# A change to a kernel

A Trainium2 kernel in raw Bass. Each change is traced through the code before it is run; then its result is given, and at the end why.

## The inputs

From the reference program:

~~~python
D_MODEL = 1024
BATCH = 1
SEQ = 256
DEPTH = 1
DEC_BATCH = 8
DEC_SEQ = 1
PAST_LEN = 1024
PAGE_SIZE = 128
N_HEADS_A = 8
HEAD_DIM_A = 64
MOBA_BLOCK = 256
MOBA_TOPK = 3
N_HEADS_B = 4
HEAD_DIM_B = 64
V_DIM_B = 2 * HEAD_DIM_B
WIDTH_A = N_HEADS_A * HEAD_DIM_A
WIDTH_B = N_HEADS_B * 2 * HEAD_DIM_B
D_IN = 3 * WIDTH_A + 3 * WIDTH_B + 2 * D_MODEL
D_FF = 2816
N_MOD = 9
Q_BLOCK = 128
RMS_EPS = 1e-6
kernel_name = "hybrid_moba_diffattn_macaron_step"
~~~

The reference program's inputs, by name, type and shape:

~~~text
x_prompt: float32 [1, 256, 1024]
x_sample: float32 [8, 1, 1024]
cache_k_moba: float32 [1, 80, 128, 8, 64]
cache_v_moba: float32 [1, 80, 128, 8, 64]
cache_k_diff: float32 [1, 80, 128, 4, 128]
cache_v_diff: float32 [1, 80, 128, 4, 128]
page_table: int32 [8, 8]
c_prompt: float32 [1, 1024]
c_sample: float32 [8, 1024]
w_ada: float32 [1, 1024, 9216]
b_ada: float32 [1, 9216]
norm_ffn1: float32 [1, 1024]
ffn1_w_gate: float32 [1, 1024, 2816]
ffn1_w_up: float32 [1, 1024, 2816]
ffn1_w_down: float32 [1, 2816, 1024]
norm_mix: float32 [1, 1024]
w_in: float32 [1, 1024, 5120]
qn_moba: float32 [1, 64]
kn_moba: float32 [1, 64]
qn_diff: float32 [1, 64]
kn_diff: float32 [1, 64]
lambda_q1: float32 [1, 64]
lambda_k1: float32 [1, 64]
lambda_q2: float32 [1, 64]
lambda_k2: float32 [1, 64]
subln_diff: float32 [1, 128]
w_branch_moba: float32 [1, 512, 1024]
w_branch_diff: float32 [1, 512, 1024]
w_out: float32 [1, 1024, 1024]
norm_ffn2: float32 [1, 1024]
ffn2_w_gate: float32 [1, 1024, 2816]
ffn2_w_up: float32 [1, 1024, 2816]
ffn2_w_down: float32 [1, 2816, 1024]
~~~

## The kernel

This version passes the check below. Parts that the changes do not touch are left out, as marked.

~~~python
from contextlib import ExitStack
import numpy as np
import concourse.bass as bass
from concourse import mybir
F32 = mybir.dt.float32
F32R = mybir.dt.float32r
I32 = mybir.dt.int32
ALU = mybir.AluOpType
ACT = mybir.ActivationFunctionType
AX = mybir.AxisListType
P = 128
D = 1024
KC = D // P
TP = 256
TS = 8
T = TP + TS
FF = 2816
FC = FF // P
NPAIR = FC // 2
NMOD = 9
PAST = 1024
PAGE = 128
NPG = PAST // PAGE
NPHYS = 80
EPS = 1e-6
LAM_INIT = 0.2
UNIT = 2048
SLOTS = 4
ADAC = NMOD * D // 512
KVS = 2
RW = 152
BIG = 1e30
W_FF1, W_DN1 = 0, 22
W_QKV, W_GATE, W_BR, W_OUT = 34, 46, 54, 58
W_FF2, W_DN2 = 62, 84
ADA_PRO = 4
def stream_plan():
    plan = []
    ada = lambda c: [("ada", c, 0), ("ada", c, 1)]
    for c in range(ADA_PRO):
        plan += ada(c)
    for i in range(NPAIR):
        plan += [("w", W_FF1 + 2 * i)] + ada(ADA_PRO + i) + [("w", W_FF1 + 2 * i + 1)]
    for i in range(2):
        plan += [("w", W_DN1 + 6 * i + u) for u in range(6)] + ada(ADA_PRO + NPAIR + i)
    plan += [("w", W_QKV + u) for u in range(6)] + ada(ADAC - 1)
    plan += [("w", n) for n in range(W_QKV + 6, W_DN2 + 12)]
    return plan
PLAN = stream_plan()
POS = {key: i for i, key in enumerate(PLAN)}
def slot_of(key):
    return POS[key] % SLOTS
def landed(key):
    return 16 * (POS[key] // SLOTS + 1)
CW = {}
def _columns():
    at = 0
    for name, w in (("ident", 128), ("blockdiag", 128), ("ones", 128), ("half", 2), ("sel9", 9), ("sel8", 8),
                    ("negslope", 1), ("pageslope", 8), ("coef1", 1), ("coeflam", 1), ("rowA", 1), ("tri", 16),
                    ("dist", 384), ("distrow", 128), ("maskA", 512), ("maskB", 512)):
        CW[name] = (at, w)
        at += w
    return at
NCONST = _columns()
def slope_of_row(j):
    return 2.0 ** -(j + 1) if j < 8 else 2.0 ** (-2.0 * ((j - 8) // 2 + 1))
def constants():
    c = np.zeros((P, NCONST), np.float32)
    def put(name, a):
        c[:, CW[name][0]:CW[name][0] + CW[name][1]] = a
    p = np.arange(P)
    put("ident", np.eye(P))
    put("blockdiag", p[:, None] // 64 == p[None] // 64)
    put("ones", 1.0)
    put("half", np.stack([p < 64, p >= 64], 1))
    put("sel9", (p[:, None] % 32) == np.arange(9)[None])
    put("sel8", (p[:, None] // 16) == np.arange(8)[None])
    slope = np.array([slope_of_row(r % 16) for r in p])
    put("negslope", -slope[:, None])
    put("pageslope", slope[:, None] * 128.0 * np.arange(8)[None])
    isb1 = ((p % 16) >= 8) & (p % 2 == 1)
    put("coef1", (~isb1)[:, None])
    put("coeflam", isb1[:, None])
    put("rowA", ((p % 16) < 8)[:, None])
    n = np.arange(4)
    put("tri", np.broadcast_to((n[None, :] < n[:, None]).reshape(1, 16), (P, 16)))
    k = np.arange(256)
# ... lines 88 to 97 left out
class Chain:
    def __init__(self, eng, sem):
        self.eng, self.sem, self.base, self.n = eng, sem, 0, 0
    def link(self, ins):
        ins.then_inc(self.sem, 1)
        self.n += 1
        self.eng.wait_ge(self.sem, self.base + self.n)
    def enter(self, i, first, per):
        self.base, self.n, self.per = self.n + (i - first) * per, 0, per
        self.at = self.base
    def leave(self, before, count):
        assert self.n == self.per
        self.base, self.n = 0, before + count * self.per
def build(nc, A, O):
    ctx = ExitStack()
    with ctx:
        at = [((nc.sbuf_base + 31) // 32) * 32]
        end = nc.sbuf_usable_end
        def place(name, shape, dt=F32, where=None):
            size = int(np.prod(shape[1:])) * 4
            where = where if where is not None else at
            h = nc.alloc_sbuf_tensor_at(name, shape, dt, offset=where[0])
            where[0] = (where[0] + size + 31) // 32 * 32
            assert where[0] <= end, (name, where[0], end)
            return h
        def sem(name):
            return ctx.enter_context(nc.semaphore(name))
# ... lines 125 to 153 left out
        kv = [[place(f"kv{a}{s}", [P, 4, 512], where=r) for s in range(KVS)] for a in "AB"]
        qT = place("qT", [P, KC, T], where=r)
        kT = place("kT", [P, KC, T], where=r)
        vtok = place("vtok", [P, 2, D], where=r)
        vtoks = place("vtoks", [TS, D], where=r)
        gT = place("gT", [P, 2 * KC, T], where=r)
        stat = place("stat", [P, 64], where=r)
        sall = place("sall", [P, NPG, RW], where=r)
        area = r[0]
        r = [area]
        vT = place("vT", [P, 2, T], where=r)
        kst = place("kst", [P, 2, 256], where=r)
        ksts = place("ksts", [TS, 256], where=r)
        sqb = place("sqb", [P, 2, T], where=r)
        r = [area]
        kTs = [[place(f"kTs{a}{s}", [P, 512], where=r) for s in range(2)] for a in "AB"]
        r = [area]
        prob = place("prob", [P, PAST], where=r)
        b0 = place("b0", [P, P], where=r)
        ecur = place("ecur", [P, P], where=r)
# ... lines 174 to 177 left out
        om = place("om", [P, 2, 512], where=r)
        r = [pts_at]
        pts = [place(f"pts{h}", [P, 384], where=r) for h in range(2)]
        qblk = place("qblk", [P, P], where=r)
        ncur = place("ncur", [P, 1], where=r)
        ev0 = place("ev0", [P, P], where=r)
        r = [area]
        osq = place("osq", [P, 4, T], where=r)
        bank = ctx.enter_context(nc.psum_tensor("bank", [P, 8, 512], F32))
        def C(name, lo=0, hi=None):
            a, w = CW[name]
            return const[:, a + lo:a + (w if hi is None else hi)]
        ident = C("ident")
# ... lines 191 to 203 left out
        s_lamsum, s_lamexp = sem("lambda_sums"), sem("lambda_exp")
        s_proj, s_nsum, s_nvar, s_nrstd, s_qk = sem("proj_out"), sem("head_squares_summed"), sem("head_variance"), sem("head_rstd"), sem("qk_ready")
        s_turn, s_tok, s_rowout = sem("kv_turned"), sem("kv_tokens_ready"), sem("kv_rows_stored")
        s_qblk, s_kTp = sem("q_blocks_ready"), [sem(f"k_turned{a}") for a in "AB"]
        s_kv = [[sem(f"kv_landed{a}{s}") for s in range(KVS)] for a in "AB"]
        s_kTs, s_kS = [sem(f"k_turned_ready{a}") for a in "AB"], [sem(f"k_scored{a}") for a in "AB"]
        s_red = sem("scores_ready")
        s_sig, s_sigend = sem("gate_out"), sem("last_gates_ready")
        s_ecur, s_cur = sem("current_products"), sem("current_scores")
        s_lT, s_logit, s_prob, s_pscaled, s_diag = sem("scores_turned"), sem("logits_ready"), sem("probs_ready"), sem("probs_scaled"), sem("diag_ready")
        s_dps, s_dcur = sem("current_weights_psum"), sem("current_weights_ready")
        s_pT, s_pTs = sem("probs_turned"), sem("probs_turned_ready")
        s_pv, s_pvd, s_om, s_ext = sem("v_used"), sem("sample_out"), sem("sample_masked"), sem("sample_extracted")
# ... lines 217 to 222 left out
        s_vch, s_ach = sem("vector_steps"), sem("scalar_steps")
# ... lines 224 to 227 left out
        def km(w):
            return w[0].rearrange("(k p) n -> p k n", p=P)
        def ff_block(w, i):
            return km(w)[:, :, bass.ds(i * 256, 256)]
        def fixed_block(n):
# ... lines 233 to 245 left out
            return km(A["w_out"])[:, :, c:c + 256], KC, 256
        def half_view(tensor, key, t):
            n = key[1]
            nk, w = (KC, 256) if W_FF1 <= n < W_DN1 or W_FF2 <= n < W_DN2 else fixed_block(n)[1:]
            return tensor[:, 0:nk * w].rearrange("p (k n) -> p k n", k=nk)[:, :, t * w // 2:(t + 1) * w // 2]
        def half_done(n, t):
            return 2 * n + t + 1
        CACHE_K = (A["cache_k_moba"][0].rearrange("n t h d -> n t (h d)"), A["cache_k_diff"][0].rearrange("n t h d -> n t (h d)"))
        CACHE_V = (A["cache_v_moba"][0].rearrange("n t h d -> n t (h d)"), A["cache_v_diff"][0].rearrange("n t h d -> n t (h d)"))
        def load_half(eng, ab, cache, s, half, use):
            for q in range(4):
                g = 4 * half + q
                page = eng.value_load(A["page_table"][s:s + 1, g:g + 1], min_val=0, max_val=NPHYS - 1)
                eng.dma_start(kv[ab][use % KVS][:, q, :], cache[bass.ds(page, 1)].rearrange("a t d -> (a t) d")).then_inc(s_kv[ab][use % KVS], 16)
        def kv_landed(use):
            return 64 * (use // KVS + 1)
        def kv_load(eng, ab, use):
            s, half = divmod(use % 16, 2)
            prev = use - KVS
            if 0 <= prev < 16:
                eng.wait_ge(s_kTs[ab], 4 * prev + 4)
            elif prev >= 16:
                eng.wait_ge(s_pv, 2 * (prev - 16) + ab + 1)
            load_half(eng, ab, (CACHE_K if use < 16 else CACHE_V)[ab], s, half, use)
        def turned_page(eng, ab, s, g, copy):
            eng.wait_ge(s_kTp[ab], NPG * s + g + 1)
            if NPG * s + g >= 2:
                eng.wait_ge(s_kS[ab], NPG * s + g - 1)
            copy(kTs[ab][g % 2][:, :], bank[:, 2 + 2 * (g % 2) + ab, :]).then_inc(s_kTs[ab], 1)
        def gate(eng, s, func):
            eng.wait_ge(s_gemm, half_done(W_GATE + s, 1))
            b = 2 if s == 7 else 0
            nc.scalar.activation(gT[:, 2 * s:2 * s + 2, :], bank[:, b:b + 2, 0:T], func).then_inc(s_sig, 1)
        @block.sync
        def _(sp):
            def slot_free(key, shift=0):
                if POS[key] < SLOTS:
                    return
                prev = PLAN[POS[key] - SLOTS]
                if prev[0] == "ada":
                    sp.wait_ge(s_ada, prev[1] + 1 + shift)
                else:
                    sp.wait_ge(s_lo, half_done(prev[1], 1) + 2 * shift)
            def load_ada(c, half, key, shift=0):
                slot_free(key, shift)
                src = A["w_ada"][0].rearrange("(k p) n -> p k n", p=P)[:, 4 * half:4 * half + 4, bass.ds(c * 512, 512)]
                s = slot_of(key)
                sp.dma_start(raw[s][:, :].rearrange("p (k n) -> p k n", k=4), src).then_inc(s_raw[s], 16)
            def load_w(n):
                src, nk, w = fixed_block(n)
                slot_free(("w", n))
                s = slot_of(("w", n))
                sp.dma_start(raw[s][:, 0:nk * w].rearrange("p (k n) -> p k n", k=nk), src).then_inc(s_raw[s], 16)
            def load_ff(w, i, key, shift=0):
                slot_free(key, shift)
                s = slot_of(key)
                sp.dma_start(raw[s][:, :].rearrange("p (k n) -> p k n", k=KC), ff_block(w, i)).then_inc(s_raw[s], 16)
# ... lines 303 to 305 left out
            def ff1_step(i, first, rate):
                d = i - first if rate else 0
                load_ff(gate_w[0], i, ("w", W_FF1 + 2 * first), 2 * d)
                load_ada(ADA_PRO + i, 0, ("ada", ADA_PRO + first, 0), d)
                load_ada(ADA_PRO + i, 1, ("ada", ADA_PRO + first, 1), d)
                load_ff(up_w[0], i, ("w", W_FF1 + 2 * first + 1), 2 * d)
# ... lines 312 to 341 left out
            def ff2_pair(i, key_pair, d):
                load_ff(gate_w[1], i, ("w", W_FF2 + 2 * key_pair), 2 * d)
                load_ff(up_w[1], i, ("w", W_FF2 + 2 * key_pair + 1), 2 * d)
# ... lines 345 to 384 left out
        def _(a):
# ... lines 386 to 389 left out
            def hi(n, t, key=None, d=0):
                key = key or ("w", n)
                s = slot_of(key)
                a.wait_ge(s_raw[s], landed(key) + 16 * d)
                if not (isinstance(n, int) and n < 2):
                    recut = isinstance(n, int) and n in (W_BR, W_BR + 1, W_OUT, W_OUT + 1)
                    a.wait_ge(s_gemm, half_done(n, 1 if recut else t) - 4)
                nc.scalar.activation(half_view(whi[key[1] % 2], key, t), half_view(raw[s], key, t), ACT.Copy).then_inc(s_hi, 1)
            def ada_row(c):
                a.wait_ge(s_ada, c + 1)
                if not (isinstance(c, int) and c == 0):
                    a.wait_ge(s_sel, c)
                nc.scalar.activation(adarow[:, :], bank[:, 4, :], ACT.Copy).then_inc(s_adarow, 1)
            def squares(cb, ready, count):
                a.wait_ge(ready, count)
                nc.scalar.activation(work[:, 2 * cb:2 * cb + 2, :], x[:, 2 * cb:2 * cb + 2, :], ACT.Square).then_inc(s_sq, 1)
            def root(ap, ready, count, done):
                a.wait_ge(ready, count)
                nc.scalar.activation(ap, ap, ACT.Sqrt).then_inc(done, 1)
            def norm_hi(t):
                sh = 3 * t * KC
                for c in range(KC):
                    a.wait_ge(s_h, KC * t + c + 1)
                    nc.scalar.activation(hhi[:, c, 0:TP], work[:, c, 0:TP], ACT.Identity, bias=mod[:, sh + c, 0:1]).then_inc(s_hhi, 1)
            def silu(i, base, pairs):
                a.wait_ge(s_gemm, half_done(base + 2 * i, 1))
                if not (isinstance(i, int) and i + pairs == 0):
                    a.wait_ge(s_act, pairs + i)
                nc.scalar.activation(sil[:, :, :], bank[:, 0:2, 0:T], ACT.Silu).then_inc(s_sil, 1)
            def act_hi(i, pairs):
                a.wait_ge(s_act, pairs + i + 1)
                nc.scalar.activation(ahi[:, bass.ds(2 * i, 2), :], act[:, :, :], ACT.Copy).then_inc(s_ahi, 1)
            def ff_turn(i, base, pairs, key_i, d, ada):
                k = lambda u: ("w", base + 2 * key_i + u)
                hi(base + 2 * i + 1, 1, k(1), d)
                silu(i, base, pairs)
                if ada:
                    ada_row(ADA_PRO + i)
                hi(base + 2 * i + 2, 0, k(2), d)
                hi(base + 2 * i + 2, 1, k(2), d)
                hi(base + 2 * i + 3, 0, k(3), d)
                act_hi(i, pairs)
# ... lines 432 to 450 left out
            def y_out(cb):
                a.wait_ge(s_yT, cb + 1)
                nc.scalar.activation(yst[:, :, cb * 256:cb * 256 + 256], bank[:, 4, :].rearrange("p (a n) -> p a n", a=2), ACT.Copy).then_inc(s_ys, 1)
                nc.scalar.activation(ysts[:, cb * 256:cb * 256 + 256], bank[0:TS, 5, 0:256], ACT.Copy).then_inc(s_ys, 1)
            def down(first, ada):
                for m in range(3, 27 if ada else 24):
                    if ada and m == 17:
                        ada_row(ADA_PRO + NPAIR)
                    if not ada and m in (14, 20):
                        y_out((m - 14) // 6)
                    if ada and m in (11, 17, 23):
                        squares((m - 11) // 6, s_xup, (m - 11) // 6 + 1)
                    hi(first + m // 2, m % 2)
# ... lines 464 to 469 left out
            for u in range(12):
# ... lines 471 to 489 left out
                else:
                    if toks:
                        a.wait_ge(s_turn, toks)
                    nc.scalar.activation(vT[:, :, :], src, ACT.Copy).then_inc(s_proj, 1)
                if kind > 0:
                    toks += 1
            for s in range(TS):
# ... lines 497 to 499 left out
                elif s <= 6:
                    gate(a, s - 1, ACT.Sigmoid)
                for g in range(NPG):
                    turned_page(a, 0, s, g, lambda out, in_: nc.scalar.activation(out, in_, ACT.Copy))
                if s < 6:
                    hi(W_GATE + s + 1, 1)
                    hi(W_GATE + s + 2, 0)
# ... lines 507 to 513 left out
            gate(a, 7, ACT.Copy)
            a.wait_ge(s_logit, 1)
            nc.scalar.activation(prob[:, :], prob[:, :], ACT.Exp, bias=stat[:, 3:4], accum_out=stat[:, 4:5])
            nc.scalar.activation(stat[:, 5:6], ncur[:, :], ACT.Exp, bias=stat[:, 3:4]).then_inc(s_prob, 1)
            def prompt_exp(c):
                for h in range(2):
                    a.wait_ge(s_plog, 2 * c + h + 1)
                    o = 16 * h + 16
                    nc.scalar.activation(plog[h][:, 0:128], plog[h][:, 0:128], ACT.Exp, bias=stat[:, o + 3:o + 4], accum_out=stat[:, o + 5:o + 6])
                    nc.scalar.activation(plog[h][:, 128:384], plog[h][:, 128:384], ACT.Exp, bias=stat[:, o + 4:o + 5],
                                         accum_out=stat[:, o + 6:o + 7]).then_inc(s_pexp, 1)
            a.wait_ge(s_pT, 1)
            nc.scalar.activation(sall[:, :, 0:P], bank[:, 6:8, :].rearrange("p a (g r) -> p (a g) r", g=4), ACT.Copy).then_inc(s_pTs, 1)
            a.wait_ge(s_dps, 1)
            nc.scalar.activation(dcur[:, 0:P], bank[0:TS, 3, 0:P], ACT.Copy).then_inc(s_dcur, 1)
            npp = 0
            prompt_exp(0)
            for c in range(KC):
                for h in range(2 if c < 4 else 1):
                    npp += 1
                    a.wait_ge(s_ppT, npp)
                    if c:
                        a.wait_ge(s_po, c)
                    nc.scalar.activation(pts[h][:, :], bank[:, 6 + h, 0:384], ACT.Copy).then_inc(s_pps, 1)
                if c + 1 < KC:
                    prompt_exp(c + 1)
                a.wait_ge(s_po, c + 1)
                nc.scalar.activation(work[:, c, 0:TP], bank[:, 2, 0:TP], ACT.Copy).then_inc(s_pout, 1)
            a.wait_ge(s_samp, 1)
            a.wait_ge(s_pout, KC)
            nc.scalar.activation(osq[:, :, :], work[:, 4:8, :], ACT.Square).then_inc(s_osq, 1)
            nc.scalar.activation(hhi[:, 0:4, :], work[:, 0:4, :], ACT.Copy).then_inc(s_ohi, 1)
            nc.scalar.activation(gT[:, 12:16, :], gT[:, 12:16, :], ACT.Sigmoid).then_inc(s_sigend, 1)
            root(osq[:, :, :], s_ovar, 1, s_orstd)
            a.wait_ge(s_o, 1)
            nc.scalar.activation(hhi[:, 4:8, :], work[:, 4:8, :], ACT.Copy).then_inc(s_ohi, 1)
            for m in range(4, 10):
                hi(W_BR + m // 2, m % 2)
            a.wait_ge(s_mix, 1)
            nc.scalar.activation(ahi[:, 0:4, :], gT[:, 0:4, :], ACT.Copy).then_inc(s_ahi, 1)
            hi(W_OUT + 1, 0)
            hi(W_OUT + 1, 1)
            a.wait_ge(s_mix, 2)
            nc.scalar.activation(ahi[:, 4:8, :], gT[:, 4:8, :], ACT.Copy).then_inc(s_ahi, 1)
            for m in range(4, 11):
                if m in (6, 8, 10):
# ... lines 560 to 573 left out
        def _(v):
            ch = Chain(v, s_vch)
            dve = nc.vector
            def lo(n, t, key=None, d=0):
                key = key or ("w", n)
                s = slot_of(key)
                v.wait_ge(s_raw[s], landed(key) + 16 * d)
                v.wait_ge(s_hi, half_done(n, t))
                dve.tensor_tensor(half_view(wlo[key[1] % 2], key, t), half_view(raw[s], key, t), half_view(whi[key[1] % 2], key, t).bitcast(F32),
                                  ALU.subtract).then_inc(s_lo, 1)
            def mod_add(c):
                v.wait_ge(s_sel, c + 1)
                b = par[:, bass.ds(R_BADA + 4 * c, 4)].unsqueeze(2).broadcast_to([P, 4, 9])
                dve.tensor_tensor(mod[:, bass.ds(4 * c, 4), :], bank[:, 5, 0:36].rearrange("p (t m) -> p t m", t=4), b, ALU.add).then_inc(s_mod, 1)
            def coefficients(t, row):
                m0 = (3 * t + 1) * KC
                gain = par[:, row:row + KC].unsqueeze(2).broadcast_to([P, KC, 9])
                ch.link(dve.scalar_tensor_tensor(out=mod[:, m0:m0 + KC, :], in0=mod[:, m0:m0 + KC, :], scalar=1.0, in1=gain, op0=ALU.add, op1=ALU.mult))
            def variance(t):
                v.wait_ge(s_ssum, t + 1)
                ch.link(dve.tensor_scalar(rstd[:, 0, :], bank[:, 6, 0:T], 1.0 / D, EPS, ALU.mult, ALU.add))
                dve.reciprocal(rstd[:, 0, :], rstd[:, 0, :]).then_inc(s_var, 1)
# ... lines 596 to 604 left out
                def scaled(c):
                    dve.scalar_tensor_tensor(out=work[:, c, 0:TP], in0=x[:, c, 0:TP], scalar=mod[:, sc + c, 0:1], in1=rstd[:, 0, 0:TP],
                                             op0=ALU.mult, op1=ALU.mult).then_inc(s_h, 1)
# ... lines 608 to 615 left out
            def act_mul(i, base, pairs):
                v.wait_ge(s_sil, pairs + i + 1)
                v.wait_ge(s_gemm, half_done(base + 2 * i + 1, 1))
                dve.tensor_tensor(act[:, :, :], sil[:, :, :], bank[:, 2:4, 0:T], ALU.mult).then_inc(s_act, 1)
            def act_lo(i, ahis):
                v.wait_ge(s_ahi, ahis + i + 1)
                dve.tensor_tensor(alo[:, bass.ds(2 * i, 2), :], act[:, :, :], ahi[:, bass.ds(2 * i, 2), :].bitcast(F32), ALU.subtract).then_inc(s_alo, 1)
            def ff_turn(i, base, pairs, ahis, key_i, d, ada):
                k = lambda u: ("w", base + 2 * key_i + u)
                lo(base + 2 * i + 1, 1, k(1), d)
                lo(base + 2 * i + 2, 0, k(2), d)
                lo(base + 2 * i + 2, 1, k(2), d)
                lo(base + 2 * i + 3, 0, k(3), d)
                act_mul(i, base, pairs)
                act_lo(i, ahis)
                if ada:
                    mod_add(ADA_PRO + i)
            def x_update(b, m0, gate):
                g = gate * KC + m0
                if x_update.n:
                    v.wait_ge(s_xup, x_update.n)
                x_update.n += 1
                for t in range(2):
                    dve.scalar_tensor_tensor(out=x[:, m0 + t, 0:TP], in0=bank[:, b + t, 0:TP], scalar=mod[:, g + t, 0:1], in1=x[:, m0 + t, 0:TP],
                                             op0=ALU.mult, op1=ALU.add)
                ch.link(dve.tensor_tensor(tmps[:, :, :], bank[:, b:b + 2, TP:T], mod[:, g:g + 2, 1:9], ALU.mult))
                dve.tensor_tensor(x[:, m0:m0 + 2, TP:T], x[:, m0:m0 + 2, TP:T], tmps[:, :, :], ALU.add).then_inc(s_xup, 1)
# ... lines 643 to 651 left out
            dve.tensor_scalar(misc[:, 2:4], C("half"), misc[:, 0:1], None, ALU.mult).then_inc(s_par, 1)
# ... lines 653 to 698 left out
            def head_variance(u):
                v.wait_ge(s_nsum, nk)
                if nk > 1:
                    v.wait_ge(s_qk, nk - 1)
                ch.link(dve.tensor_scalar(rstd[:, :, :], bank[:, 6:8, 0:T], 1.0 / 64, EPS, ALU.mult, ALU.add))
                dve.reciprocal(rstd[:, :, :], rstd[:, :, :]).then_inc(s_nvar, 1)
            def head_norm(u):
                ab, kind, p = u // 6, u % 6 // 2, u % 2
                v.wait_ge(s_nrstd, nk)
                dst = (qT, kT)[kind][:, 4 * ab + 2 * p:4 * ab + 2 * p + 2, :]
                g = 8 + 2 * kind + ab
                dve.scalar_tensor_tensor(out=dst, in0=dst, scalar=misc[:, g:g + 1], in1=rstd[:, :, :], op0=ALU.mult, op1=ALU.mult).then_inc(s_qk, 1)
            def tokens(u):
                ab, kind, p = u // 6, u % 6 // 2, u % 2
                v.wait_ge(s_turn, tk)
                f0 = 512 * ab + 256 * p
                if kind == 1 and tk > 1:
                    v.wait_ge(s_rowout, 32 * (tk - 1))
                dst = kst[:, :, :] if kind == 1 else vtok[:, :, f0:f0 + 256]
                dsts = ksts[:, :] if kind == 1 else vtoks[:, f0:f0 + 256]
                dve.tensor_copy(dst, bank[:, 4, :].rearrange("p (a n) -> p a n", a=2)).then_inc(s_tok, 1)
                dve.tensor_copy(dsts, bank[0:TS, 5, 0:256]).then_inc(s_tok, 1)
# ... lines 721 to 737 left out
                if u == 8:
                    mod_add(ADAC - 1)
            v.wait_ge(s_qk, 8)
            qv = qblk[:, :].rearrange("p (s c h) -> p s c h", s=TS, h=2)
            for h in range(2):
                ins = dve.tensor_scalar(qv[:, :, :, h], qT[:, :, TP:T].rearrange("p c s -> p s c"), C("half", h, h + 1), None, ALU.mult)
            ins.then_inc(s_qblk, 1)
            v.wait_ge(s_turn, 8)
            prod = work[:, 0, 0:64].rearrange("p (c s) -> p c s", c=KC)
            ch.link(dve.tensor_tensor(prod, qT[:, :, TP:T], kT[:, :, TP:T], ALU.mult))
            for h in range(2):
                ins = dve.tensor_scalar(ev0[:, :].rearrange("p (s c h) -> p s c h", s=TS, h=2)[:, :, :, h], prod.rearrange("p c s -> p s c"), C("half", h, h + 1), None, ALU.mult)
            ins.then_inc(s_ecur, 1)
            v.wait_ge(s_mod, ADAC)
            coefficients(2, R_N3)
            ch.link(dve.tensor_scalar(mod[:, 8 * KC:9 * KC, :], mod[:, 8 * KC:9 * KC, :], 0.5, None, ALU.mult))
            v.wait_ge(s_cur, 1)
            dve.tensor_copy(ncur[:, :], bank[:, 7, 0:1]).then_inc(s_qblk, 1)
            def scores(s):
                v.wait_ge(s_kS[0], NPG * s + NPG)
                v.wait_ge(s_kS[1], NPG * s + NPG)
                dve.tensor_copy(sall[:, :, 16 * s:16 * s + 16], bank[:, 6 + s % 2, 0:P].rearrange("p (g j) -> p g j", g=NPG)).then_inc(s_red, 1)
            v.wait_ge(s_rowout, 16 * 16)
            for s in range(TS):
                for g in range(NPG):
                    turned_page(v, 1, s, g, dve.tensor_copy)
                    if g == 1 and s:
                        scores(s - 1)
                if s < 6:
                    lo(W_GATE + s + 1, 1)
                    lo(W_GATE + s + 2, 0)
                if s == 6:
                    lo(W_GATE + 7, 1)
            scores(TS - 1)
            ch.link(dve.tensor_scalar(b0[:, :], C("distrow"), C("negslope"), None, ALU.mult))
            v.wait_ge(s_lT, 1)
            blk = stat[:, 8:12]
            ch.link(dve.tensor_reduce(blk, bank[:, 4:6, :].rearrange("p a (b n) -> p (a b) n", n=256), AX.X, ALU.add))
            bm = blk.unsqueeze(1).broadcast_to([P, 4, 4])
            bn = blk.unsqueeze(2).broadcast_to([P, 4, 4])
            gt = stat[:, 16:32].rearrange("p (n m) -> p n m", n=4)
# ... lines 779 to 785 left out
            ch.link(dve.tensor_scalar(stat[:, 12:16], stat[:, 12:16], C("rowA"), None, ALU.mult))
            pen = stat[:, 12:16].unsqueeze(2).broadcast_to([P, 4, 2])
            ch.link(dve.tensor_tensor(stat[:, 48:56].rearrange("p (b g) -> p b g", b=4), C("pageslope").rearrange("p (b g) -> p b g", b=4), pen, ALU.add))
            for g in range(NPG):
                ins = dve.scalar_tensor_tensor(out=prob[:, 128 * g:128 * g + 128], in0=bank[:, 4 + g // 4, 128 * (g % 4):128 * (g % 4) + 128],
                                               scalar=stat[:, 48 + g:49 + g], in1=b0[:, :], op0=ALU.add, op1=ALU.add)
            ch.link(ins)
            ch.link(dve.tensor_reduce(stat[:, 2:3], prob[:, :], AX.X, ALU.max))
            ch.link(dve.tensor_tensor(stat[:, 2:3], stat[:, 2:3], ncur[:, :], ALU.max))
            dve.tensor_scalar(stat[:, 3:4], stat[:, 2:3], -1.0, None, ALU.mult).then_inc(s_logit, 1)
            lo(W_BR, 0)
            lo(W_BR, 1)
            v.wait_ge(s_prob, 1)
            ch.link(dve.tensor_tensor(stat[:, 6:7], stat[:, 4:5], stat[:, 5:6], ALU.add))
            ch.link(dve.reciprocal(stat[:, 6:7], stat[:, 6:7]))
            ch.link(dve.tensor_tensor(stat[:, 6:7], stat[:, 6:7], misc[:, 7:8], ALU.mult))
            dve.tensor_scalar(prob[:, :], prob[:, :], stat[:, 6:7], None, ALU.mult).then_inc(s_pscaled, 1)
            ch.link(dve.tensor_tensor(stat[:, 5:6], stat[:, 5:6], stat[:, 6:7], ALU.mult))
            dve.tensor_scalar(ecur[:, :], ident, stat[:, 5:6], None, ALU.mult).then_inc(s_diag, 1)
            ch.link(dve.memset(dcur[:, :], 0.0))
            dve.memset(sall[:, :, P:RW], 0.0).then_inc(s_diag, 1)
            lo(W_BR + 1, 0)
            lo(W_BR + 1, 1)
            def prompt_logits(c):
                for h in range(2):
                    j = 2 * c + h
                    v.wait_ge(s_psc, j + 1)
                    o = 16 * h + 16
                    if c:
                        v.wait_ge(s_ppT, min(2 * c, 8) + max(c - 4, 0))
                    ch.link(dve.scalar_tensor_tensor(out=plog[h][:, :], in0=C("dist"), scalar=-slope_of_row(j), in1=bank[:, h, 0:384], op0=ALU.mult, op1=ALU.add))
                    ch.link(dve.tensor_reduce(stat[:, o:o + 3], plog[h][:, :].rearrange("p (a n) -> p a n", n=128), AX.X, ALU.max))
                    ch.link(dve.tensor_tensor(stat[:, o + 1:o + 2], stat[:, o + 1:o + 2], stat[:, o + 2:o + 3], ALU.max))
                    dve.tensor_scalar(stat[:, o + 3:o + 5], stat[:, o:o + 2], -1.0, None, ALU.mult).then_inc(s_plog, 1)
            prompt_logits(0)
            for c in range(KC):
# ... lines 822 to 844 left out
            v.wait_ge(s_ext, TS)
            dve.tensor_copy(work[:, :, TP:T], bank[:, 3, 0:64].rearrange("p (c s) -> p c s", c=KC)).then_inc(s_samp, 1)
            v.wait_ge(s_pout, KC)
            v.wait_ge(s_ohi, 1)
# ... lines 849 to 857 left out
            for q in range(4):
# ... lines 859 to 871 left out
                else:
                    ch.link(ins)
                    ga = gT[:, 4 * half:4 * half + 4, :]
                    dve.tensor_tensor(ga, ga, g, ALU.add).then_inc(s_mix, 1)
            for half in range(2):
                v.wait_ge(s_ahi, NPAIR + half + 1)
# ... lines 878 to 896 left out
        def _(pe):
            mm = nc.tensor.matmul
            def product(b, slot, k, w, col, xh, xl, start, stop):
                wh = whi[slot][:, k * w + col:k * w + col + P]
                wl = wlo[slot][:, k * w + col:k * w + col + P]
                out = bank[:, b, 0:T]
                mm(out, wh, xh, start=start, stop=False)
                mm(out, wh, xl, start=False, stop=False)
                return mm(out, wl, xh, start=False, stop=stop)
            def block_half(b, n, parity, half, xh, xl, nk=KC, w=256, k0=0, first=True, last=True, chunks=None):
                pe.wait_ge(s_lo, half_done(n, half))
                per = w // P // 2
                for t in range(half * per, half * per + per):
                    for k in range(nk):
                        if chunks and t == 0:
                            pe.wait_ge(chunks[0], chunks[1](k))
                        ins = product(b + t, parity, k, w, t * P, xh[:, k0 + k, :], xl[:, k0 + k, :], first and k == 0, last and k == nk - 1)
                ins.then_inc(s_gemm, 1)
            def ada(c, key_c=None, d=0):
                key_c = c if key_c is None else key_c
                if not (isinstance(c, int) and c == 0):
                    pe.wait_ge(s_adarow, c)
                for half in range(2):
                    key = ("ada", key_c, half)
                    s = slot_of(key)
                    pe.wait_ge(s_raw[s], landed(key) + 16 * d)
                    for j in range(4):
                        ins = mm(bank[32 * j:32 * j + 32, 4, :], csilu[:, 4 * half + j, :], raw[s][:, 512 * j:512 * j + 512], start=(half == 0), stop=(half == 1))
                ins.then_inc(s_ada, 1)
            def ada_turn(c):
                pe.wait_ge(s_adarow, c + 1)
                if not (isinstance(c, int) and c == 0):
                    pe.wait_ge(s_mod, c)
                for t in range(4):
                    ins = mm(bank[:, 5, 9 * t:9 * t + 9], adarow[:, P * t:P * t + P], C("sel9"), start=True, stop=True)
                ins.then_inc(s_sel, 1)
            def norm_sum(t, cb):
                pe.wait_ge(s_sq, 4 * t + cb + 1)
                for c in (2 * cb, 2 * cb + 1):
                    ins = mm(bank[:, 6, 0:T], C("ones"), work[:, c, :], start=(c == 0), stop=(c == KC - 1))
                if cb == 3:
                    ins.then_inc(s_ssum, 1)
# ... lines 939 to 964 left out
            def ff_gate(i, n, pairs, chunks=None):
                if not (isinstance(i, int) and i + pairs == 0):
                    pe.wait_ge(s_sil, pairs + i)
                for t in range(2):
                    block_half(0, n, 0, t, hhi, hlo, chunks=chunks)
            def ff_up(i, n, pairs):
                if not (isinstance(i, int) and i + pairs == 0):
                    pe.wait_ge(s_act, pairs + i)
                for t in range(2):
                    block_half(2, n, 1, t, hhi, hlo)
            def ff1_turn(i, key_i, d, chunks=None):
                ff_gate(i, W_FF1 + 2 * i, 0, chunks)
                ada(ADA_PRO + i, ADA_PRO + key_i, d)
                ff_up(i, W_FF1 + 2 * i + 1, 0)
                ada_turn(ADA_PRO + i)
# ... lines 980 to 1012 left out
            def y_turn(cb):
                pe.wait_ge(s_xup, 8 + cb + 1)
                if cb:
                    pe.wait_ge(s_ys, 2 * cb)
                for t in range(2):
                    for tt in range(2):
                        nc.tensor.transpose(bank[:, 4, 256 * tt + P * t:256 * tt + P * t + P], x[:, 2 * cb + t, P * tt:P * tt + P], ident)
                    ins = nc.tensor.transpose(bank[0:TS, 5, P * t:P * t + P], x[:, 2 * cb + t, TP:T], ident)
                ins.then_inc(s_yT, 1)
            down(W_DN1, NPAIR, NPAIR, 0, True)
            nk = tk = 0
            for u in range(13):
# ... lines 1025 to 1033 left out
                if u > 0 and kind < 2:
                    pe.wait_ge(s_proj, w + 1)
                    if nk:
                        pe.wait_ge(s_nvar, nk)
                    for t in range(2):
                        ins = mm(bank[:, 6 + t, 0:T], C("blockdiag"), sqb[:, t, :], start=True, stop=True)
# ... lines 1040 to 1043 left out
                if u > 0 and kind > 0:
                    ab, p = w // 6, w % 2
                    if kind == 1:
                        pe.wait_ge(s_qk, nk)
                    else:
                        pe.wait_ge(s_proj, w + 1)
# ... lines 1050 to 1064 left out
                    ada_turn(ADAC - 1)
            pe.wait_ge(s_ecur, 1)
            mm(bank[:, 7, 0:1], ev0[:, :], C("ones", 0, 1), start=True, stop=True).then_inc(s_cur, 1)
            def page_turn(s, g):
                for ab in range(2):
                    use = 2 * s + g // 4
                    if g % 4 == 0:
                        pe.wait_ge(s_kv[ab][use % KVS], kv_landed(use))
                    if NPG * s + g >= 2:
                        pe.wait_ge(s_kTs[ab], NPG * s + g - 1)
                    b = 2 + 2 * (g % 2) + ab
                    for c in range(4):
                        ins = nc.tensor.transpose(bank[:, b, P * c:P * c + P], kv[ab][use % KVS][:, g % 4, P * c:P * c + P], ident)
                    ins.then_inc(s_kTp[ab], 1)
            def page_scores(s, g):
                if g == 0 and s >= 2:
                    pe.wait_ge(s_red, s - 1)
                for ab in range(2):
                    pe.wait_ge(s_kTs[ab], NPG * s + g + 1)
                    for c in range(4):
                        j = 2 * (4 * ab + c)
                        ins = mm(bank[:, 6 + s % 2, 16 * g + j:16 * g + j + 2], kTs[ab][g % 2][:, P * c:P * c + P], qblk[:, 16 * s + j:16 * s + j + 2],
                                 start=True, stop=True)
                    ins.then_inc(s_kS[ab], 1)
            def gate_block(s):
                if s == 0:
                    pe.wait_ge(s_proj, 12)
                else:
                    pe.wait_ge(s_sig, s if s < 7 else 6)
                for t in range(2):
                    block_half(2 if s == 7 else 0, W_GATE + s, (W_GATE + s) % 2, t, hhi, hlo)
            pe.wait_ge(s_qblk, 1)
            pe.wait_ge(s_cur, 1)
            pe.wait_ge(s_proj, 12)
            pe.wait_ge(s_tok, 16)
            for s in range(TS):
                if s == 0:
                    page_turn(s, 0)
                for g in range(NPG):
                    if g + 1 < NPG:
                        page_turn(s, g + 1)
                    if s == 1 and g == 0:
                        pe.wait_ge(s_qblk, 2)
                    page_scores(s, g)
                if s < 6:
                    gate_block(s)
                if s + 1 < TS:
                    page_turn(s + 1, 0)
            pe.wait_ge(s_red, TS)
            for g in range(NPG):
                ins = nc.tensor.transpose(bank[:, 4 + g // 4, P * (g % 4):P * (g % 4) + P], sall[:, g, 0:P], ident)
            ins.then_inc(s_lT, 1)
            gate_block(6)
            gate_block(7)
            def prompt_scores(c):
                for h in range(2):
                    r0, r1 = 64 * h, 64 * h + 64
                    mm(bank[:, h, 0:128], qT[r0:r1, c, 0:128], kT[r0:r1, c, 0:128], start=True, stop=True)
                    mm(bank[:, h, 128:384], qT[r0:r1, c, 128:256], kT[r0:r1, c, 0:256], start=True, stop=True).then_inc(s_psc, 1)
            pe.wait_ge(s_sig, 7)
            prompt_scores(0)
            pe.wait_ge(s_pscaled, 1)
            for g in range(NPG):
                ins = nc.tensor.transpose(bank[:, 6 + g // 4, P * (g % 4):P * (g % 4) + P], prob[:, P * g:P * g + P], ident)
            ins.then_inc(s_pT, 1)
            pe.wait_ge(s_diag, 2)
            pe.wait_ge(s_sig, TS)
            mm(bank[0:TS, 3, 0:P], C("sel8"), ecur[:, :], start=True, stop=True).then_inc(s_dps, 1)
            npp = 0
            pe.wait_ge(s_pTs, 1)
            pe.wait_ge(s_dcur, 1)
            for c in range(KC):
                if c:
                    pe.wait_ge(s_om, c)
                for half in range(2):
                    for ab in range(2):
                        use = 16 + 2 * c + half
                        pe.wait_ge(s_kv[ab][use % KVS], kv_landed(use))
                        r0 = 16 * c + 8 * ab
                        for q in range(4):
# ... lines 1145 to 1210 left out
OUTS = [("y_prompt", (1, TP, D)), ("y_sample", (TS, 1, D)),
# ... lines 1212 to 1215 left out
DIRECT = ["x_prompt", "x_sample", "cache_k_moba", "cache_v_moba", "cache_k_diff", "cache_v_diff", "page_table", "w_ada",
          "ffn1_w_gate", "ffn1_w_up", "ffn1_w_down", "w_in", "w_branch_moba", "w_branch_diff", "w_out",
          "ffn2_w_gate", "ffn2_w_up", "ffn2_w_down"]
def kernel(**inputs):
# ... lines 1220 to 1231 left out
    A = {k: nc.dram_tensor(f"in_{k}", a.shape, mybir.dt.from_np(a.dtype), kind="ExternalInput").ap() for k, a in arrays.items()}
    O = {k: nc.dram_tensor(f"out_{k}", s, F32, kind="ExternalOutput").ap() for k, s in OUTS}
# ... lines 1234 to 1237 left out
~~~

## The check

Each version is built for the chip and then run in the instruction-level simulator with its race detector on. The run must end, and the outputs must be finite and agree with the reference within bounds. A version can fail by a data race, a semaphore race, a deadlock, NaN or inf, wrong values, a read of memory that it has not written, or a refusal by the build. The simulator fills memory that was never written with NaN and refuses most reads of bytes that still belong to an earlier tile. The race detector takes semaphore waits and drains, with what follows from them, as order. Queue order serves between TensorE's matmuls and transposes, except in the row-tile case below; on another engine it does not order a compute instruction's write after an earlier compute instruction's read, whatever the distance. It also counts as data races, when nothing orders them, two engines on one PSUM bank and 32-partition quadrant, reads included; two matmuls from different row tiles of one tiling mode into one bank and quadrant; and two Pool instructions in which different Q7 cores both read or both write the same 16 partitions, the cores being counted from each operand's start partition. A wait on an engine's compute instruction covers its earlier compute instructions. Most reads of SBUF or PSUM bytes last written under another tensor's name are refused, padding included.

## Change 1, to the kernel above

~~~diff
--- before.py
+++ after.py
@@ -55,7 +55,7 @@
 CW = {}
 def _columns():
     at = 0
-    for name, w in (("ident", 128), ("blockdiag", 128), ("ones", 128), ("half", 2), ("sel9", 9), ("sel8", 8),
+    for name, w in (("ident", 128), ("blockdiag", 128), ("ones", 128), ("half", 2), ("sel9", 9), ("sel8", 8), ("perm", 128),
                     ("negslope", 1), ("pageslope", 8), ("coef1", 1), ("coeflam", 1), ("rowA", 1), ("tri", 16),
                     ("dist", 384), ("distrow", 128), ("maskA", 512), ("maskB", 512)):
         CW[name] = (at, w)
@@ -74,14 +74,16 @@
     put("ones", 1.0)
     put("half", np.stack([p < 64, p >= 64], 1))
     put("sel9", (p[:, None] % 32) == np.arange(9)[None])
-    put("sel8", (p[:, None] // 16) == np.arange(8)[None])
-    slope = np.array([slope_of_row(r % 16) for r in p])
+    row_s, row_j = p % 32 // 4, 8 * (p % 4 // 2) + 2 * (p // 32) + p % 2
+    put("sel8", row_s[:, None] == np.arange(8)[None])
+    put("perm", (16 * row_s + row_j)[:, None] == p[None])
+    slope = np.array([slope_of_row(j) for j in row_j])
     put("negslope", -slope[:, None])
     put("pageslope", slope[:, None] * 128.0 * np.arange(8)[None])
-    isb1 = ((p % 16) >= 8) & (p % 2 == 1)
+    isb1 = (row_j >= 8) & (p % 2 == 1)
     put("coef1", (~isb1)[:, None])
     put("coeflam", isb1[:, None])
-    put("rowA", ((p % 16) < 8)[:, None])
+    put("rowA", (row_j < 8)[:, None])
     n = np.arange(4)
     put("tri", np.broadcast_to((n[None, :] < n[:, None]).reshape(1, 16), (P, 16)))
     k = np.arange(256)
@@ -158,8 +160,10 @@
         vtoks = place("vtoks", [TS, D], where=r)
         gT = place("gT", [P, 2 * KC, T], where=r)
         stat = place("stat", [P, 64], where=r)
+        sall_at = r[0]
         sall = place("sall", [P, NPG, RW], where=r)
         area = r[0]
+        qpad = [place(f"qpad{s}", [P, KC, 64], where=[sall_at + s * KC * 64 * 4]) for s in range(2)]
         r = [area]
         vT = place("vT", [P, 2, T], where=r)
         kst = place("kst", [P, 2, 256], where=r)
@@ -178,7 +182,6 @@
         om = place("om", [P, 2, 512], where=r)
         r = [pts_at]
         pts = [place(f"pts{h}", [P, 384], where=r) for h in range(2)]
-        qblk = place("qblk", [P, P], where=r)
         ncur = place("ncur", [P, 1], where=r)
         ev0 = place("ev0", [P, P], where=r)
         r = [area]
@@ -204,13 +207,13 @@
         s_lamsum, s_lamexp = sem("lambda_sums"), sem("lambda_exp")
         s_proj, s_nsum, s_nvar, s_nrstd, s_qk = sem("proj_out"), sem("head_squares_summed"), sem("head_variance"), sem("head_rstd"), sem("qk_ready")
         s_turn, s_tok, s_rowout = sem("kv_turned"), sem("kv_tokens_ready"), sem("kv_rows_stored")
-        s_qblk, s_kTp = sem("q_blocks_ready"), [sem(f"k_turned{a}") for a in "AB"]
+        s_qpad, s_kTp = sem("q_padded"), [sem(f"k_turned{a}") for a in "AB"]
         s_kv = [[sem(f"kv_landed{a}{s}") for s in range(KVS)] for a in "AB"]
         s_kTs, s_kS = [sem(f"k_turned_ready{a}") for a in "AB"], [sem(f"k_scored{a}") for a in "AB"]
-        s_red = sem("scores_ready")
+        s_ncur = sem("own_scores_ready")
         s_sig, s_sigend = sem("gate_out"), sem("last_gates_ready")
         s_ecur, s_cur = sem("current_products"), sem("current_scores")
-        s_lT, s_logit, s_prob, s_pscaled, s_diag = sem("scores_turned"), sem("logits_ready"), sem("probs_ready"), sem("probs_scaled"), sem("diag_ready")
+        s_logit, s_prob, s_pscaled, s_diag = sem("logits_ready"), sem("probs_ready"), sem("probs_scaled"), sem("diag_ready")
         s_dps, s_dcur = sem("current_weights_psum"), sem("current_weights_ready")
         s_pT, s_pTs = sem("probs_turned"), sem("probs_turned_ready")
         s_pv, s_pvd, s_om, s_ext = sem("v_used"), sem("sample_out"), sem("sample_masked"), sem("sample_extracted")
@@ -267,7 +270,9 @@
             elif prev >= 16:
                 eng.wait_ge(s_pv, 2 * (prev - 16) + ab + 1)
             load_half(eng, ab, (CACHE_K if use < 16 else CACHE_V)[ab], s, half, use)
-        def turned_page(eng, ab, s, g, copy):
+        def chunk_of(ab, g):
+            return (g + 2 * ab) % 4
+        def turned_chunk(eng, ab, s, g, copy):
             eng.wait_ge(s_kTp[ab], NPG * s + g + 1)
             if NPG * s + g >= 2:
                 eng.wait_ge(s_kS[ab], NPG * s + g - 1)
@@ -500,7 +505,7 @@
                 elif s <= 6:
                     gate(a, s - 1, ACT.Sigmoid)
                 for g in range(NPG):
-                    turned_page(a, 0, s, g, lambda out, in_: nc.scalar.activation(out, in_, ACT.Copy))
+                    turned_chunk(a, 0, s, g, lambda out, in_: nc.scalar.activation(out, in_, ACT.Copy))
                 if s < 6:
                     hi(W_GATE + s + 1, 1)
                     hi(W_GATE + s + 2, 0)
@@ -738,41 +743,47 @@
                 if u == 8:
                     mod_add(ADAC - 1)
             v.wait_ge(s_qk, 8)
-            qv = qblk[:, :].rearrange("p (s c h) -> p s c h", s=TS, h=2)
-            for h in range(2):
-                ins = dve.tensor_scalar(qv[:, :, :, h], qT[:, :, TP:T].rearrange("p c s -> p s c"), C("half", h, h + 1), None, ALU.mult)
-            ins.then_inc(s_qblk, 1)
+            for buf in range(2):
+                ins = dve.memset(qpad[buf][:, :, :], 0.0)
+            ch.link(ins)
+            def pad_q(s):
+                if s >= 2:
+                    for ab in range(2):
+                        v.wait_ge(s_kS[ab], NPG * (s - 1))
+                for h in range(2):
+                    ins = dve.tensor_scalar(qpad[s % 2][:, :, 30 + h], qT[:, :, TP + s], C("half", h, h + 1), None, ALU.mult)
+                ins.then_inc(s_qpad, 1)
+            pad_q(0)
+            pad_q(1)
             v.wait_ge(s_turn, 8)
             prod = work[:, 0, 0:64].rearrange("p (c s) -> p c s", c=KC)
             ch.link(dve.tensor_tensor(prod, qT[:, :, TP:T], kT[:, :, TP:T], ALU.mult))
-            for h in range(2):
-                ins = dve.tensor_scalar(ev0[:, :].rearrange("p (s c h) -> p s c h", s=TS, h=2)[:, :, :, h], prod.rearrange("p c s -> p s c"), C("half", h, h + 1), None, ALU.mult)
+            for ab in range(2):
+                for h in range(2):
+                    ins = dve.tensor_scalar(ev0[:, :].rearrange("p (m s a h) -> p m s a h", m=4, s=TS, a=2)[:, :, :, ab, h], prod[:, 4 * ab:4 * ab + 4, :],
+                                            C("half", h, h + 1), None, ALU.mult)
             ins.then_inc(s_ecur, 1)
             v.wait_ge(s_mod, ADAC)
             coefficients(2, R_N3)
             ch.link(dve.tensor_scalar(mod[:, 8 * KC:9 * KC, :], mod[:, 8 * KC:9 * KC, :], 0.5, None, ALU.mult))
             v.wait_ge(s_cur, 1)
-            dve.tensor_copy(ncur[:, :], bank[:, 7, 0:1]).then_inc(s_qblk, 1)
-            def scores(s):
-                v.wait_ge(s_kS[0], NPG * s + NPG)
-                v.wait_ge(s_kS[1], NPG * s + NPG)
-                dve.tensor_copy(sall[:, :, 16 * s:16 * s + 16], bank[:, 6 + s % 2, 0:P].rearrange("p (g j) -> p g j", g=NPG)).then_inc(s_red, 1)
+            dve.tensor_copy(ncur[:, :], bank[:, 7, 0:1]).then_inc(s_ncur, 1)
             v.wait_ge(s_rowout, 16 * 16)
             for s in range(TS):
                 for g in range(NPG):
-                    turned_page(v, 1, s, g, dve.tensor_copy)
-                    if g == 1 and s:
-                        scores(s - 1)
+                    turned_chunk(v, 1, s, g, dve.tensor_copy)
+                    if g == 2 and 1 <= s < TS - 1:
+                        pad_q(s + 1)
                 if s < 6:
                     lo(W_GATE + s + 1, 1)
                     lo(W_GATE + s + 2, 0)
                 if s == 6:
                     lo(W_GATE + 7, 1)
-            scores(TS - 1)
+            for ab in range(2):
+                v.wait_ge(s_kS[ab], NPG * TS)
             ch.link(dve.tensor_scalar(b0[:, :], C("distrow"), C("negslope"), None, ALU.mult))
-            v.wait_ge(s_lT, 1)
             blk = stat[:, 8:12]
-            ch.link(dve.tensor_reduce(blk, bank[:, 4:6, :].rearrange("p a (b n) -> p (a b) n", n=256), AX.X, ALU.add))
+            ch.link(dve.tensor_reduce(blk, bank[:, 6:8, :].rearrange("p a (b n) -> p (a b) n", n=256), AX.X, ALU.add))
             bm = blk.unsqueeze(1).broadcast_to([P, 4, 4])
             bn = blk.unsqueeze(2).broadcast_to([P, 4, 4])
             gt = stat[:, 16:32].rearrange("p (n m) -> p n m", n=4)
@@ -787,7 +798,7 @@
             pen = stat[:, 12:16].unsqueeze(2).broadcast_to([P, 4, 2])
             ch.link(dve.tensor_tensor(stat[:, 48:56].rearrange("p (b g) -> p b g", b=4), C("pageslope").rearrange("p (b g) -> p b g", b=4), pen, ALU.add))
             for g in range(NPG):
-                ins = dve.scalar_tensor_tensor(out=prob[:, 128 * g:128 * g + 128], in0=bank[:, 4 + g // 4, 128 * (g % 4):128 * (g % 4) + 128],
+                ins = dve.scalar_tensor_tensor(out=prob[:, 128 * g:128 * g + 128], in0=bank[:, 6 + g // 4, 128 * (g % 4):128 * (g % 4) + 128],
                                                scalar=stat[:, 48 + g:49 + g], in1=b0[:, :], op0=ALU.add, op1=ALU.add)
             ch.link(ins)
             ch.link(dve.tensor_reduce(stat[:, 2:3], prob[:, :], AX.X, ALU.max))
@@ -801,7 +812,7 @@
             ch.link(dve.tensor_tensor(stat[:, 6:7], stat[:, 6:7], misc[:, 7:8], ALU.mult))
             dve.tensor_scalar(prob[:, :], prob[:, :], stat[:, 6:7], None, ALU.mult).then_inc(s_pscaled, 1)
             ch.link(dve.tensor_tensor(stat[:, 5:6], stat[:, 5:6], stat[:, 6:7], ALU.mult))
-            dve.tensor_scalar(ecur[:, :], ident, stat[:, 5:6], None, ALU.mult).then_inc(s_diag, 1)
+            dve.tensor_scalar(ecur[:, :], C("perm"), stat[:, 5:6], None, ALU.mult).then_inc(s_diag, 1)
             ch.link(dve.memset(dcur[:, :], 0.0))
             dve.memset(sall[:, :, P:RW], 0.0).then_inc(s_diag, 1)
             lo(W_BR + 1, 0)
@@ -1065,27 +1076,26 @@
                     ada_turn(ADAC - 1)
             pe.wait_ge(s_ecur, 1)
             mm(bank[:, 7, 0:1], ev0[:, :], C("ones", 0, 1), start=True, stop=True).then_inc(s_cur, 1)
-            def page_turn(s, g):
+            def chunk_turn(s, g):
                 for ab in range(2):
                     use = 2 * s + g // 4
+                    m = chunk_of(ab, g)
                     if g % 4 == 0:
                         pe.wait_ge(s_kv[ab][use % KVS], kv_landed(use))
                     if NPG * s + g >= 2:
                         pe.wait_ge(s_kTs[ab], NPG * s + g - 1)
                     b = 2 + 2 * (g % 2) + ab
-                    for c in range(4):
-                        ins = nc.tensor.transpose(bank[:, b, P * c:P * c + P], kv[ab][use % KVS][:, g % 4, P * c:P * c + P], ident)
+                    for q in range(4):
+                        ins = nc.tensor.transpose(bank[:, b, P * q:P * q + P], kv[ab][use % KVS][:, q, P * m:P * m + P], ident)
                     ins.then_inc(s_kTp[ab], 1)
-            def page_scores(s, g):
-                if g == 0 and s >= 2:
-                    pe.wait_ge(s_red, s - 1)
+            def chunk_scores(s, g):
+                pe.wait_ge(s_qpad, s + 1)
                 for ab in range(2):
+                    m = chunk_of(ab, g)
+                    at_ = 30 - (4 * s + 2 * ab)
                     pe.wait_ge(s_kTs[ab], NPG * s + g + 1)
-                    for c in range(4):
-                        j = 2 * (4 * ab + c)
-                        ins = mm(bank[:, 6 + s % 2, 16 * g + j:16 * g + j + 2], kTs[ab][g % 2][:, P * c:P * c + P], qblk[:, 16 * s + j:16 * s + j + 2],
-                                 start=True, stop=True)
-                    ins.then_inc(s_kS[ab], 1)
+                    mm(bank[32 * m:32 * m + 32, 6 + g // 4, :], qpad[s % 2][:, 4 * ab + m, at_:at_ + 32], kTs[ab][g % 2][:, :],
+                       start=(s == 0 and g % 4 < 2), stop=(s == TS - 1 and g % 4 >= 2)).then_inc(s_kS[ab], 1)
             def gate_block(s):
                 if s == 0:
                     pe.wait_ge(s_proj, 12)
@@ -1093,27 +1103,23 @@
                     pe.wait_ge(s_sig, s if s < 7 else 6)
                 for t in range(2):
                     block_half(2 if s == 7 else 0, W_GATE + s, (W_GATE + s) % 2, t, hhi, hlo)
-            pe.wait_ge(s_qblk, 1)
-            pe.wait_ge(s_cur, 1)
             pe.wait_ge(s_proj, 12)
             pe.wait_ge(s_tok, 16)
+            pe.wait_ge(s_nvar, nk)
+            chunk_turn(0, 0)
+            chunk_turn(0, 1)
+            pe.wait_ge(s_ncur, 1)
             for s in range(TS):
-                if s == 0:
-                    page_turn(s, 0)
-                for g in range(NPG):
-                    if g + 1 < NPG:
-                        page_turn(s, g + 1)
-                    if s == 1 and g == 0:
-                        pe.wait_ge(s_qblk, 2)
-                    page_scores(s, g)
+                for g in range(0, NPG, 2):
+                    for ahead in (g + 2, g + 3):
+                        if ahead < NPG:
+                            chunk_turn(s, ahead)
+                        elif s + 1 < TS:
+                            chunk_turn(s + 1, ahead - NPG)
+                    chunk_scores(s, g)
+                    chunk_scores(s, g + 1)
                 if s < 6:
                     gate_block(s)
-                if s + 1 < TS:
-                    page_turn(s + 1, 0)
-            pe.wait_ge(s_red, TS)
-            for g in range(NPG):
-                ins = nc.tensor.transpose(bank[:, 4 + g // 4, P * (g % 4):P * (g % 4) + P], sall[:, g, 0:P], ident)
-            ins.then_inc(s_lT, 1)
             gate_block(6)
             gate_block(7)
             def prompt_scores(c):
@@ -1125,7 +1131,7 @@
             prompt_scores(0)
             pe.wait_ge(s_pscaled, 1)
             for g in range(NPG):
-                ins = nc.tensor.transpose(bank[:, 6 + g // 4, P * (g % 4):P * (g % 4) + P], prob[:, P * g:P * g + P], ident)
+                ins = mm(bank[:, 6 + g // 4, P * (g % 4):P * (g % 4) + P], prob[:, P * g:P * g + P], C("perm"), start=True, stop=True)
             ins.then_inc(s_pT, 1)
             pe.wait_ge(s_diag, 2)
             pe.wait_ge(s_sig, TS)
~~~

### Trace

**Step 1: the hunks in order.**
- Constants: a new `perm` of 128 columns. `sel8`, `negslope`, `pageslope`, `coef1`, `coeflam` and `rowA` move to a new row order given by `row_s`, `row_j`.
- Placement: `qpad0` and `qpad1`, [P, 8, 64], lie over `sall`. `qblk` goes, so `ncur` and `ev0` move down 512 bytes.
- Semaphores: `s_qblk` becomes `s_qpad` and `s_ncur`. `s_red` and `s_lT` go.
- ACT and DVE: `turned_chunk` has the same waits as before. `chunk_of` is new.
- DVE: memset of qpad, `pad_q`, a new `ev0` view, no `scores`. Scores are read from banks 6-7.
- `ecur` is built from `perm`.
- PE: there are `chunk_turn` and `chunk_scores`, and the scores accumulate in banks 6-7. There is a new prologue, two chunks ahead, and no final transposes.
- PE: the probability transposes become matmuls with `perm`.

**Step 2: is the row map consistent?**
The moving window is `at_ = 30 - (4*s + 2*ab)`, and q sits in columns 30 and 31. It lands at output row 4s+2ab+h of a 32-row group at 32m.
- s=0, ab=0: window 30..61, q at rows 0 and 1.
- s=3, ab=1: at_=16, rows 14 and 15.
- s=7, ab=1: at_=0, rows 30 and 31.

The largest index is 61, below 64. For p=32m+4s+2ab+h, `row_s` = s and `row_j` = 8ab+2m+h, the old j=2(4ab+m)+h. The slopes, `rowA` and `coeflam` follow the same j. The `ev0` view `(m s a h)` has index 32m+4s+2a+h, so `ncur` agrees. Its four writes cover all 128 columns before the last one increments `s_ecur`.

**Step 3: do the accumulation flags hold?**
Each group is bank 6+g//4 with quadrant m.
- g=0: ab 0 takes m=0, ab 1 takes m=2.
- g=1: m=1 and m=3. These four have start at s=0.
- g=2: m=2 and m=0. g=3: m=3 and m=1. No start.

So every quadrant gets start exactly once, first, and g=4..7 repeats this in bank 7. Stop falls on g%4>=2 at s=7, the last visit. The Trainium skill's PSUM page says that `first_mm` clears bits of the bank in the written quadrants only, so starting m=1 does not disturb m=0. The other windows add zero times finite keys. The old `bank[:, 7, 0:1]` value is overwritten by start. All K are 128 rows, so there are no different row tiles. Output width is 512 fp32, one bank.

**Step 4: are the key columns in the right place?**
`chunk_turn` puts page q of the half in columns 128q. For g=5, use=2s+1, ab=0, m=1: bank 7 columns 128q hold page 4+q. The reader takes page g from bank 6+g//4 at 128*(g%4). The block sums over `bank[:, 6:8, :]` keep page order.

**Step 5: can the two-ahead pipeline lock or overwrite?**
With n=8s+g, a turn waits kTs≥n-1, the copy of n-2 from the same bank pair. A copy waits kS≥n-1, the score of n-2.
- First trip: turns 0 and 1, then 2 (needs copy 0) and 3 (needs copy 1), then scores 0 and 1. Copies 0 and 1 need no score.
- Middle, n=30: turns 32 and 33 need copies 30 and 31, which need scores 28 and 29, already issued.
- Last, n=62: no turn ahead; scores 62 and 63 wait kTs 63 and 64.

K slot reuse waits `4*prev + 4` copies. Use 3 reuses slot 1 after 8 copies, exactly chunks 0..7. Turn 12 is issued before scores 10, needing copy 10 and the load of use 3. No cycle appears. Gate block s follows score (s,7), and ACT and DVE finish their copies of s before their next weight pieces.

**Step 6: can `pad_q` rewrite a buffer in use?**
At s=1, g=2 DVE writes qpad0 for sample 2 after kS≥8 on both sides, so all sample 0 readers have ended. At s=6 it writes qpad1 for 7 after kS≥48. PE for s waits `s_qpad` ≥ s+1: counts 1 and 2 come before the loop, 3 at s=1, 8 at s=6. The needed kS values already exist at that point. The opening memsets are closed by `ch.link(ins)`, whose wait covers the first one too. The same-engine rewrite at s≥2 is ordered through PE's wait and kS.

**Step 7: does qpad over sall read foreign bytes?**
qpad takes 2×2048=4096 bytes; sall has 8×152×4=4864. The later sall writes are ACT over 0:P after `s_pT`, and the DVE memset over P:152 after kS≥64. Together they cover all 152 columns before use. PE's qpad reads end before both. The memset now precedes the key loop; it follows `s_qk` 8, after the projections. What earlier lay beneath is in left-out lines.

**Step 8: bank handovers in the prologue.**
Turns 0 and 1 write banks 2-5. `s_proj` 12 closes ACT's reads and `s_tok` 16 closes DVE's reads of 4 and 5, with the earlier `mod_add`. `s_ncur` closes DVE's read of bank 7 before the scores; `s_nvar` closes banks 6-7. Scores 62 and 63 wait kTs 63 and 64 of both sides before `gate_block(7)` writes banks 2 and 3. DVE reads banks 6-7 after both kS≥64, while PE moves to banks 0-3. PE returns to 6-7 only after `s_pscaled`.

**Step 9: kTs, prob and b0 overlap.**
prob and b0 lie over kTs. The two kS waits precede the b0 write, so all readers and ACT's copies have ended. Could ACT's second copy hit `kst` while its row store reads it? kTsA1 spans area+2048..4096 and kst +2112..4160. ACT's start of s=0 is left out. Its printed gating by `s_kTp` had no store wait before either, and the new prologue keeps `s_tok`, so this change adds no shown conflict.

**Step 10: moved `ncur` and `ev0`.**
They stay inside the span formerly held by qblk, ncur and ev0. `ncur` lives until `s_prob`; pts is written later. DVE's own read of `ncur` is ordered through PE's `s_ncur` wait and kS.

**Step 11: do the perm products restore the order?**
`prob.T @ perm` puts row p at column 16*row_s+row_j, for all 128 columns. `sel8` with `ecur` = perm × stat gives sample s, column 16s+j. Everything later sees the old order. Both operands are F32 in SBUF and the output is in PSUM, which is legal. One nonzero term per sum keeps values accurate.

**Step 12: space.**
const grows by 512 bytes; the fixed placements are left out, so the total cannot be formed.

**Step 13: weighing.**
No printed line gives a fault. The riskiest new access is the long accumulation in banks 6-7 with one start per quadrant, closed by `start=(s == 0 and g % 4 < 2)` together with `chunk_of`. Leftover risk lies in hidden lines: the space total and what lay under sall. The forecast is that the version passes.

Verdict before the run: it passes the check (chance of passing: 84 in 100).

### Result

The version passed the check.

## Why change 1 passed

A near version failed with a data race:

~~~text
RaceCondition: Single-core race (core 0)
WRITE(b0_101) without proper synchronization with prior op WRITE(kTsB0_98) which is DVE instruction #357, but this WRITE is only synchronized with DVE instructions through #356.
Prior Instruction I-6922 : DVE TensorCopy wait:S[k_scoredB]>=61 out=[dt.float32@kTsB0_98_set:[[512, 128], [1, 512]]] in=[dt.float32@bank_set+1536:[[4096, 128], [1, 512]]]  update:S[k_turned_readyB]++1
[cut]
~~~

From that version to this one:

~~~diff
--- before.py
+++ after.py
@@ -780,7 +780,7 @@
                 if s == 6:
                     lo(W_GATE + 7, 1)
-            ch.link(dve.tensor_scalar(b0[:, :], C("distrow"), C("negslope"), None, ALU.mult))
             for ab in range(2):
                 v.wait_ge(s_kS[ab], NPG * TS)
+            ch.link(dve.tensor_scalar(b0[:, :], C("distrow"), C("negslope"), None, ALU.mult))
             blk = stat[:, 8:12]
             ch.link(dve.tensor_reduce(blk, bank[:, 6:8, :].rearrange("p a (b n) -> p (a b) n", n=256), AX.X, ALU.add))
~~~

The easiest place to break is the handover from the turned keys to the logits buffers. All sit at `area`: four `kTs` buffers of 2048 bytes, then `prob` (4096 bytes) over `kTsA0` and `kTsA1`, so `b0` starts at the first byte of `kTsB0`. The removed `scores(TS - 1)` carried two waits for 64 scores before the `b0` write. The new loop `v.wait_ge(s_kS[ab], NPG * TS)` takes their place.

The near version wrote `b0` before that loop. Its message names I-6922, a DVE copy into `kTsB0` waiting for `k_scoredB` >= 61. That is chunk 62, from bank 3. The next DVE copy waits only for 62, which covers chunks 0 to 61. Nothing then orders the `b0` write after copy 62. At 64, PE's score of chunk 62 has finished, and PE had waited for that copy through `s_kTs`.

The deciding rule comes from the message: issue order on DVE does not order the two writes. By the code, PE's read of `kTsB0` for chunk 62 was unordered with the `b0` write as well, so keys could be overwritten on a chip. That is likely and not run.

The trace in hindsight. The forecast was right. Step 9 decided it: "The two kS waits precede the b0 write". Step 13 instead called the accumulation in banks 6-7 the riskiest access; step 3 had closed that soundly, with one start per quadrant and bank. Steps 7, 9 and 12 rested partly on left-out lines: what lay under `sall`, the start of ACT's sample loop, and the space total. The pass settles that the build has room, and that the simulator met no race there in this run. It settles nothing about the chip.

To carry over. When a change removes a reading step whose waits also guarded an overlaid buffer, find the first write to the new name and check that the replacement wait, at its full count, stands before that write; the same engine's earlier write under the old name needs that order too.
